# A change to a kernel

A Trainium2 kernel in raw Bass. Each change is traced through the code before it is run; then its result is given, and at the end why.

## The inputs

From the reference program:

~~~python
D_MODEL = 1024
BATCH = 1
SEQ = 512
DEPTH = 1
DEC_BATCH = 8
DEC_SEQ = 4
PAST_LEN = 2048
PAGE_SIZE = 128
HEAD_DIM = 64
N_MLSTM_HEADS = 8
N_NSA_HEADS = 8
N_KV_HEADS = 2
GQ = N_NSA_HEADS // N_KV_HEADS
MLSTM_W = N_MLSTM_HEADS * HEAD_DIM
NSA_W = N_NSA_HEADS * HEAD_DIM
MIX_WIDTH = MLSTM_W + NSA_W
KV_W = N_KV_HEADS * HEAD_DIM
MLSTM_CHUNK = 64
MLSTM_CONV = 4
CMP_BLOCK = 32
SEL_BLOCK = 64
SEL_TOPK = 16
WINDOW = 512
NSA_QBLOCK = 64
N_BUCKETS = 32
MAX_DISTANCE = 128
D_FF = 2688
FFN_CONV = 3
ALPHA = (2.0 * DEPTH) ** 0.25
BETA = (8.0 * DEPTH) ** -0.25
LN_EPS = 1e-5
IN_SIZES = (2 * MLSTM_W, MLSTM_W, MLSTM_W, N_MLSTM_HEADS, N_MLSTM_HEADS,
            NSA_W, KV_W, KV_W, KV_W, KV_W, KV_W, KV_W, 3 * N_NSA_HEADS)
IN_WIDTH = sum(IN_SIZES)
kernel_name = "hymba_mlstm_nsa_convffn_decode_step"
~~~

The reference program's inputs, by name, type and shape:

~~~text
x_prompt: float32 [1, 512, 1024]
x_sample: float32 [8, 4, 1024]
cache_nsa_kv: float32 [160, 128, 4, 2, 64]
cache_win_kv: float32 [8, 512, 2, 2, 64]
state_mlstm_c: float32 [8, 8, 64, 64]
state_mlstm_n: float32 [8, 8, 64]
state_mlstm_m: float32 [8, 8]
state_mlstm_conv: float32 [8, 3, 1024]
state_ffn_conv: float32 [8, 2, 5376]
page_table: int32 [8, 16]
w_in: float32 [1024, 3368]
b_in: float32 [3368]
mlstm_conv_w: float32 [4, 1024]
mlstm_conv_b: float32 [1024]
mlstm_norm_w: float32 [512]
nsa_pool_w: float32 [2, 32, 2]
rel_bias: float32 [32, 8]
w_out: float32 [1024, 1024]
ln1_w: float32 [1024]
ln1_b: float32 [1024]
w_up: float32 [1024, 5376]
b_up: float32 [5376]
ffn_conv_w: float32 [3, 5376]
ffn_conv_b: float32 [5376]
w_down: float32 [2688, 1024]
b_down: float32 [1024]
ln2_w: float32 [1024]
ln2_b: float32 [1024]
~~~

## The kernel

This version passes the check below. Parts that the changes do not touch are left out, as marked.

~~~python
import math
from contextlib import ExitStack
import numpy as np
import concourse.bass as bass
from concourse import mybir
F32 = mybir.dt.float32
F32R = mybir.dt.float32r
I32 = mybir.dt.int32
ALU = mybir.AluOpType
ACT = mybir.ActivationFunctionType
AX = mybir.AxisListType.X
D = 1024
KD = D // 128
T = 512
QT = T // 128
NB, TS = 8, 4
# ... lines 17 to 21 left out
H, HD = 8, 64
# ... lines 23 to 36 left out
PAIRS, LAG = QT * 2 * GQ, 2
# ... lines 38 to 49 left out
Z_MQ, Z_MK, Z_MO, Z_MV = 11, 15, 19, 23
# ... lines 51 to 61 left out
C32, NC32 = table(("trib", 32), ("selend", 32), ("selb", 8), ("bm", 8), ("maskb", 32),
# ... lines 63 to 68 left out
def constants():
# ... lines 70 to 91 left out
    d = {"trib": same & (r[:, None] <= r[None, :]),
         "selend": same & (r[:, None] % 4 == 3),
         "selb": r[:, None] == 4 * np.arange(8)[None, :],
         "bm": r[:, None] // 4 == np.arange(8)[None, :],
# ... lines 96 to 163 left out
def layer(nc, a):
    with ExitStack() as ctx:
# ... lines 166 to 180 left out
        xt, zt, wring, whi_f, mixt, arena = (sb(*t) for t in large("", F32))
# ... lines 182 to 213 left out
        def k32(name):
            n, w = C32[name]
            return c32[:, n:n + w]
# ... lines 217 to 223 left out
        tv = arena[:, 0:2080].rearrange("p (i h c) -> p i h c", i=QT, h=H)
        tk = arena[:, 2080:4640].rearrange("p (i c) -> p i c", i=QT + 1)
        tkv = arena[:, 4640:7200].rearrange("p (i k c) -> p i k c", i=QT + 1, k=4)
# ... lines 227 to 250 left out
        tvs = gfx[0:32, 0:512]
# ... lines 252 to 259 left out
        wvs = zt[0:32, Z_MQ, 0:512]
        wks = zt[0:32, Z_MQ + 1, 0:512]
# ... lines 262 to 326 left out
        x_hi, x_lo, m_hi, m_lo = sem("x_hi"), sem("x_lo"), sem("m_hi"), sem("m_lo")
# ... lines 328 to 343 left out
        sd_in, sd_pe, sd_dve, sd_x, sd_e, sd_at = (sem(n) for n in ("sd_in", "sd_pe", "sd_dve", "sd_x", "sd_e", "sd_at"))
        sd_int, sd_iv, sd_hn, sd_vx, sd_u, sd_cn = (sem(n) for n in ("sd_int", "sd_iv", "sd_hn", "sd_vx", "sd_u", "sd_cn"))
        sd_end, sd_qz, sd_qm, sd_sc, sd_cm = (sem(n) for n in ("sd_end", "sd_qz", "sd_qm", "sd_sc", "sd_cm"))
# ... lines 347 to 395 left out
        def bc(ap, n):
            return ap.unsqueeze(len(ap.shape)).broadcast_to(list(ap.shape) + [n])
# ... lines 398 to 437 left out
        def mixed_low(dve, n):
            hi, f, lo = mix_piece(n)
            dve.wait_ge(m_hi, n + 1)
            low(dve, lo, f, hi).then_inc(m_lo, 1)
# ... lines 442 to 517 left out
        def _(sp):
# ... lines 519 to 566 left out
            sp.wait_ge(ml_s, QT)
            sp.dma_start(n0, a["n0"]).then_inc(sd_in, 16)
            sp.wait_ge(ml_ce, QT)
            sp.dma_start(a["out_c_p"], carried[:, QT % 2]).then_inc(st_cp, 16)
# ... lines 571 to 574 left out
            sp.wait_ge(sd_dve, 4)
            sp.dma_start(a["out_m_s"], s32[:, 24:32]).then_inc(stored, 16)
            load_weights(I_OUT + RING)
            sp.wait_ge(sd_end, 2)
            sp.dma_start(a["out_n_s"], n0).then_inc(st_n, 16)
            load_weights(I_OUT + RING + 1)
            sp.wait_ge(sd_cn, 4)
            sp.dma_start(a["out_c_s"], ctv).then_inc(st_cs, 16)
            load_weights(I_OUT + RING + 2)
            sp.wait_ge(st_cs, 16)
            sp.dma_start(hf, a["hf"]).then_inc(consts, 16)
            for i in range(I_OUT + RING + 3, len(ITEMS)):
                load_weights(i)
                if i == I_UP + RING:
                    sp.wait_ge(stored, 64)
                b = i - I_UP - RING
                if 0 <= b < NB:
                    sp.dma_start(a["out_win_s"][b], a["win"][b, TS:, :]).then_inc(stored, 16)
            sp.wait_ge(f_last, UP)
            sp.dma_start(a["out_fconv"], fc).then_inc(stored, 16)
            for m in range(KD):
                sp.wait_ge(ln_y, m + 1)
                sp.dma_start(a["out_y"][:, m, :], xt[:, m, :]).then_inc(stored, 16)
            sp.wait_ge(stored, 16 * (5 + NB + KD))
            for s in (st_cp, st_n, st_cs):
                sp.wait_ge(s, 16)
        @block.gpsimd
        def _(pool):
            pool.memset(uq[:, :, 0:3], 0.0).then_inc(prep, 1)
            pool.memset(ga[:, 0:T], 1.0).then_inc(prep, 1)
            pool.memset(gl[:, :], 0.0).then_inc(gl_set, 1)
            pool.wait_ge(gl_set, 1)
            pool.memset(gl[32:40, :], 1.0)
            pool.memset(gl[96:104, :], 1.0).then_inc(gl_set, 1)
            pool.wait_ge(gl_set, 2)
            pool.memset(qb, 0.0).then_inc(nd_z, 1)
            issued = [0]
            pool.wait_ge(xin[KD // 2 - 1], 16)
            for i in range(-SG, 0):
                stream_keys(pool, mybir.EngineType.Pool, 1, 0, i)
                issued[0] += 1
            pool.wait_ge(consts, NCONST)
            for n in range(ZT):
                for _, (g, i, h) in HALVES[n]:
                    stream(pool, mybir.EngineType.Pool, 1, issued, g, i, h)
            pool.wait_ge(nd_s, SETS * GROUPS)
            pool.memset(rows, 0.0).then_inc(gl_set, 1)
            pool.wait_ge(gl_set, 3)
            for s in range(2):
                for q in range(2):
                    pool.tensor_copy(by_block(rows[64 * q:64 * q + 8, s]),
                                     bc(by_head(ident[0:8, 0:8])[:, q], 128)).then_inc(ml_rc, 1)
            pool.wait_ge(g_rdy, 1)
            pool.tensor_copy(gl[64:72, 0:T], gi[:, 0:T]).then_inc(ml_rc, 1)
            pool.wait_ge(ml_rc, 5)
            def masked_rows(c):
                if c >= 2:
                    pool.wait_ge(ml_d, c - 1)
                    pool.wait_ge(ml_wv, c + 1)
                for q in range(2):
                    last = pool.tensor_tensor(by_block(rows[64 * q + 32:64 * q + 40, c % 2]),
                                              gm_neg[:, 128 * c:128 * c + 128].unsqueeze(1).broadcast_to([8, 4, 128]),
                                              bc(by_head(ident[32:40, 32:40])[:, q], 128), ALU.mult)
                last.then_inc(ml_r, 1)
                pool.wait_ge(ml_r, c + 1)
            for c in range(2):
                masked_rows(c)
            pool.wait_ge(w_used, ZT)
            pool.memset(tv[:, :, :, HD:HD + 1], 1.0).then_inc(prep, 1)
            pool.memset(scp, 0.0).then_inc(prep, 1)
            pool.wait_ge(g_em, 1)
            pool.wait_ge(prep, 3)
            pool.wait_ge(tok_k_ev, 2 * (QT + 1))
            pool.wait_ge(stored, 16 * 3)
            for i in range(QT):
                pool.wait_ge(tok_v_ev, i + 1)
                pool.tensor_tensor(wv[:, i, :, :], tv[:, i, :, :], bc(emp[:, 64 + 8 * i:72 + 8 * i], HD + 1),
                                   ALU.mult).then_inc(ml_wv, 1)
                if i >= 2:
# ... lines 654 to 659 stand in the diff
            for t in range(4):
                c3 = ctv[:, t, :].rearrange("p (b e) -> p b e", b=NB)
                pool.tensor_tensor(c3, c3, bc(scb[:, 8 * t:8 * t + 8], HD), ALU.mult).then_inc(sd_cm, 1)
            pool.wait_ge(sd_end, 2)
            pool.wait_ge(consts, NCONST + 16)
            pool.memset(uf[:, :, 0:2], 0.0).then_inc(prep, 1)
            for n in range(UP):
                pool.wait_ge(f_u, n + 1)
                pool.tensor_copy(fc[:, n, 0:2], uf[:, n % 4, 512:514])
                pool.tensor_copy(fc[:, n, 2:18].rearrange("p (b t) -> p b t", b=NB),
                                 by_sequence(uf, n, 6)[:, :, 4:6]).then_inc(f_last, 1)
        @block.scalar
        def _(act):
            def link(ins):
                step(act, "act", ins)
            act.dma_start(col[:, :], a["cols"]).then_inc(consts, 16)
            def x_high(k):
                act.wait_ge(xin[k // 2], 16)
                high(act, arena_hi[:, k, :], xt[:, k, :]).then_inc(x_hi, 1)
            for k in range(2):
                x_high(k)
            split_hi(act, 0)
            for k in range(2, KD):
                x_high(k)
            split_hi(act, 1)
            def silu(n):
                act.wait_ge(conv_done, n + 1)
                t = tq[:, n % 2, :]
                act.activation(zt[:, Z_MQ + n, 0:T], t[:, 0:T], ACT.Silu)
                act.activation(zt[:, Z_MQ + n, T:NT].rearrange("p (b t) -> p b t", b=NB),
                               by_sequence(tq, n, 7)[:, :, 0:TS], ACT.Silu).then_inc(silu_done, 1)
            def conv_rows(m):
                n = Z_MQ + m
                if m == 0:
                    act.wait_ge(prep, 1)
                if m >= 2:
                    act.wait_ge(conv_done, m - 1)
                u = uq[:, m % 2, :]
                us = u[:, 515:571].rearrange("p (b t) -> p b t", b=NB)
                act.activation(us[:, :, 0:3], hm[:, m, :].rearrange("p (b t) -> p b t", b=NB), ACT.Copy)
                act.activation(u[:, 3:515].rearrange("p (c t) -> p c t", c=2), q4[n % 2][:, :, 0:HALF],
                               ACT.Identity, bias=vec("b_in", n))
                act.activation(us[:, :, 3:7], q4[n % 2][:, 1, HALF:HALF + NS].rearrange("p (b t) -> p b t", b=NB),
                               ACT.Identity, bias=vec("b_in", n)).then_inc(z_act, 1)
            def sigmoid_rows(n):
                if n == Z_G:
                    dst, src, b = gsig[:, :], q4[n % 2][G_N:G_N + 24], vec("b_in", n, G_N, G_N + 24)
                else:
                    dst, src, b = zt[:, n, :], q4[n % 2], vec("b_in", n)
                act.activation(dst[:, 0:T].rearrange("p (c t) -> p c t", c=2), src[:, :, 0:HALF],
                               ACT.Sigmoid, bias=b)
                act.activation(dst[:, T:NT], src[:, 1, HALF:HALF + NS], ACT.Sigmoid, bias=b).then_inc(z_act, 1)
            def bundle(*name):
                act.wait_ge(nd_t, BUNDLE[name] + 1)
                return bank[5 + TURN[name] % 2]
            def keys_t(g, i):
                t, n = bundle("keys", g, i), SETS * g + (i + SG) // SG
                if n >= 1:
                    act.wait_ge(nd_s, n)
                act.activation(skt[i % SG], t, ACT.Copy).then_inc(nd_te, 1)
            def new_scores(g):
                t = bundle("new_scores", g)
                if g >= 1:
                    act.wait_ge(rel_out, 16)
                    act.wait_ge(nw_p, g)
                act.activation(score[:, g, PAST:SCW], t[:, 0:32], ACT.Copy)
                act.activation(sw[:, 512:544], t[:, 32:64], ACT.Copy).then_inc(nd_te, 1)
            def new_values():
                t = bundle("new_values")
                act.activation(vnt.rearrange("p k c -> p (k c)"), t[0:32, 0:256], ACT.Copy).then_inc(nd_te, 1)
            def compressed(p):
                act.wait_ge(pg_used, SG * PAGES * (p + 1))
                c = bank[4].rearrange("p (s e c) -> p s e c", s=SG, e=2)
                act.activation(craw, c[:, :, 0, :].unsqueeze(2).broadcast_to([128, SG, 2, HD]), ACT.Copy)
# ... lines 734 to 797 left out
            for n in range(ZT):
# ... lines 799 to 820 left out
                if TAIL - H <= n < TAIL:
                    act.wait_ge(rel_out, 16)
                    h = n - TAIL + H
                    act.dma_start(relrow.ap()[h], relone.ap()[h].unsqueeze(0).broadcast_to([128, NREL])).then_inc(rel_out, 16)
# ... lines 825 to 832 left out
            def token_columns(i):
                n = 128 if i < QT else NS
                act.wait_ge(tok_t, 3 * i + 2)
                act.activation(tk[0:n, i, :], bank[3][0:n, :], ACT.Copy, scale=QS).then_inc(tok_k_ev, 1)
# ... lines 837 to 861 left out
            for m in range(PAIRS + LAG):
# ... lines 863 to 869 left out
                if 2 < m < 4 * QT + 2 and m % 4 == 3:
# ... lines 871 to 880 left out
                if m == 20:
                    act.wait_ge(ml_s, QT)
# ... lines 883 to 889 left out
            act.wait_ge(ml_n, QT)
            act.activation(var[:, :], var[:, :], ACT.Sqrt, bias=epsc[:, :], scale=1.0 / HD).then_inc(ml_sd, 1)
            act.wait_ge(np_mx, QT)
# ... lines 893 to 900 left out
            act.wait_ge(sd_pe, 5)
# ... lines 902 to 905 left out
            act.wait_ge(sd_end, 1)
# ... lines 907 to 994 left out
            for c in range(QT):
# ... lines 996 to 1005 left out
        def _(dve):
# ... lines 1007 to 1056 left out
            def gate_maxima():
# ... lines 1058 to 1060 left out
                dve.tensor_tensor(ga[:, 512:544].rearrange("p (c h) -> p c h", h=H), bc(gm[:, 127:T:128], H),
                                  ident[0:8, 0:8].unsqueeze(1).broadcast_to([8, QT, H]), ALU.mult)
# ... lines 1063 to 1074 left out
            def table_rows():
# ... lines 1076 to 1082 left out
                for g in range(GROUPS):
                    dve.tensor_tensor(biasn[:, g, :].rearrange("p (b t) -> p b t", b=NB),
                                      bank[4][:, 0:TS].unsqueeze(1).broadcast_to([128, NB, TS]),
                                      k128("maskn")[:, 32 * g:32 * g + 32].rearrange("p (b t) -> p b t", b=NB), ALU.add)
                dve.tensor_copy(biasc, bank[4][:, 4:68])
            def sample_queries():
# ... lines 1089 to 1096 left out
                link(dve.tensor_tensor(gtmp.rearrange("p (n h) -> p n h", h=H),
                                       bank[7][:, 0:48].rearrange("p (n h) -> p n h", h=H),
                                       k128("headmask").unsqueeze(1).broadcast_to([128, 6, H]), ALU.mult))
# ... lines 1100 to 1148 left out
            def select(p):
# ... lines 1150 to 1157 left out
                for u in range(QUADS):
                    s3 = score[:, p, 512 * u:512 * u + 512].rearrange("p (n c) -> p n c", n=8)
                    dve.tensor_tensor_reduce(out=s3, in0=s3, in1=bc(left[:, 8 * u:8 * u + 8], PAST // NBLK), scale=1.0,
# ... lines 1161 to 1234 left out
            def token_columns(i):
                dve.wait_ge(tok_t, 3 * i + 1)
                if i < QT:
                    dve.tensor_copy(tv[:, i, :, 0:HD], bank[2].rearrange("p (h c) -> p h c", h=H)).then_inc(tok_v_ev, 1)
                else:
                    dve.tensor_copy(tvs, bank[2][0:NS, :]).then_inc(tok_v_ev, 1)
            def cmp_scores(i):
# ... lines 1242 to 1253 left out
                dve.tensor_tensor(v, v, bc(cmx, n), ALU.subtract).then_inc(np_cx, 1)
            def cmp_probs(i):
# ... lines 1256 to 1261 left out
                dve.tensor_tensor(v, v, bc(gsc, 4 * i + 4), ALU.mult).then_inc(np_cp, 1)
# ... lines 1263 to 1287 left out
            def decay(c):
                dve.wait_ge(ml_d, c + 1)
                dve.tensor_tensor(by_block(wx), by_block(q4[1].rearrange("p b c -> p (b c)")),
                                  causal.unsqueeze(1).broadcast_to([128, H, 128]), ALU.min).then_inc(ml_x, 1)
            def by_token_row(c0, n, t):
                return q4[1][:, :, c0:c0 + n].rearrange("p q (t e) -> p q t e", t=t)
            def carry(c):
# ... lines 1295 to 1300 left out
                link(dve.tensor_tensor(comb, by_token_row(0, 260, 4), bc(by_head(emp[:, 96 + 8 * c:104 + 8 * c]), HD + 1),
                                       ALU.mult))
                link(dve.tensor_tensor(made, kept, bc(rescale[:, 4 * c:4 * c + 4].rearrange("p (b t) -> p b t", b=2), HD + 1),
# ... lines 1304 to 1310 left out
            def divided(c):
# ... lines 1312 to 1323 left out
                ins = dve.tensor_tensor(hv, num[:, :, :, 0:HD], bc(r, HD), ALU.mult)
# ... lines 1325 to 1329 left out
            def centred_heads(c):
                hv, s8 = hc[:, c, :, :], s4[:, 0:8]
                link(dve.tensor_reduce(s8, hv, AX, ALU.add))
                link(dve.scalar_tensor_tensor(out=hv, in0=bc(s8, HD), scalar=-1.0 / HD, in1=hv,
# ... lines 1334 to 1344 left out
            for g in range(GROUPS):
                dve.tensor_copy(mixt[:, 4:8, T + 16 * g:T + 16 * g + 16], mixd[:, g])
            dve.wait_ge(prep, 3)
            dve.wait_ge(tb_in, 16)
            for m in range(PAIRS + 2):
                i, c = m // 8, m % 8
                if c == 3 and i >= 1:
                    mixed(i - 1)
                if m < PAIRS:
                    logits(m)
                if 1 <= m <= PAIRS:
                    gated(m - 1)
                if m < 2:
                    for n in ((0, 1, 2), (3, 4))[m]:
                        token_columns(n)
                if m == 2:
                    dve.wait_ge(np_kv, 1)
                    dve.tensor_tensor(vblk, bank[7][:, 0:HD].unsqueeze(1).broadcast_to([128, H, HD]),
                                      bc(k128("hblk"), HD), ALU.mult).then_inc(np_kvs, 1)
                if m < PAIRS and c == 4:
                    cmp_scores(i)
                if m < PAIRS and c == 6:
                    cmp_probs(i)
                if 2 <= m < 4 * QT + 2:
                    mlstm[(m - 2) % 4]((m - 2) // 4)
                if 6 <= m < 4 * QT + 6 and m % 4 == 2:
                    centred_heads((m - 6) // 4)
                if 6 <= m < 4 * QT + 6 and m % 4 == 3:
                    head_variance((m - 7) // 4)
                if m == 21:
                    mixed_low(dve, 0)
                if m in (23, 25):
                    out_split_lo(dve, (m - 23) // 2)
                if m == 29:
                    mixed_low(dve, 1)
            dve.wait_ge(sd_qz, 1)
            dve.tensor_copy(qm[:, :, :, 0:TS], zt[:, Z_MQ:Z_MQ + 4, T:NT].rearrange("p t (b q) -> p t b q", b=NB)) \
                .then_inc(sd_qm, 1)
            mixed(QT - 1)
            dve.wait_ge(ml_sd, 1)
            link(dve.reciprocal(var[:, :], var[:, :]))
            dve.tensor_tensor(hc[:, :, :, :].rearrange("p j h d -> p (j h) d"),
                              hc[:, :, :, :].rearrange("p j h d -> p (j h) d"), bc(var[:, :], HD),
                              ALU.mult).then_inc(ml_hn, 1)
            mixed_low(dve, 2)
            for t in range(4):
                dve.wait_ge(ml_t, t + 1)
                dve.scalar_tensor_tensor(out=mixt[:, t, 0:T], in0=bank[4 + t % 2], scalar=vec("norm_w", t),
                                         in1=zt[:, Z_MO + t, 0:T], op0=ALU.mult, op1=ALU.mult).then_inc(ml_mx, 1)
            s = lambda c: s32[:, 8 * c:8 * c + 8]
            F_, G_, M_, MT, X1, X3, X4, XN, WI, WKE, SCE, EM, DN, QN, T1, VS = (s(c) for c in range(16))
            dve.wait_ge(sd_pe, 1)
            link(dve.tensor_copy(F_, bank[7][0:32, 0:8]))
            link(dve.tensor_tensor(G_, gcol[0:32, 72:80], F_, ALU.subtract))
            g3 = gd.rearrange("p (h s) -> p h s", h=H)
            w3 = gmk.rearrange("p (h s) -> p h s", h=H)
            dve.tensor_tensor(g3, bc(G_, 32), ident[0:32, 0:32].unsqueeze(1).broadcast_to([32, 8, 32]),
                              ALU.mult).then_inc(sd_dve, 1)
            dve.wait_ge(sd_pe, 2)
            link(dve.tensor_tensor(w3, bank[7][0:32, 64:320].rearrange("p (h s) -> p h s", h=H),
                                   k32("maskb").unsqueeze(1).broadcast_to([32, 8, 32]), ALU.add))
            link(dve.tensor_reduce(M_, w3, AX, ALU.max))
            dve.tensor_tensor(M_, M_, m0, ALU.max).then_inc(sd_dve, 1)
            dve.wait_ge(sd_dve, 2)
            dve.tensor_tensor(w3, w3, bc(M_, 32), ALU.subtract).then_inc(sd_x, 1)
            link(dve.tensor_tensor(MT, F_, M_, ALU.add))
            dve.tensor_tensor(X1, m0, M_, ALU.subtract)
            dve.tensor_scalar(XN, MT, -1.0, None, ALU.mult)
            dve.wait_ge(sd_pe, 4)
            dve.tensor_tensor(X3, G_, bank[7][0:32, 8:16], ALU.subtract)
            dve.tensor_tensor(X4, m0, bank[7][0:32, 8:16], ALU.subtract).then_inc(sd_x, 1)
            dve.wait_ge(sd_e, 1)
            dve.wait_ge(sd_pe, 3)
# ... lines 1418 to 1428 stand in the diff
                    dve.wait_ge(sd_u, h - 3)
                dve.tensor_tensor(vexp[:, h % 4, :].rearrange("p (b e) -> p b e", b=NB),
                                  wvs[:, HD * h:HD * h + HD].unsqueeze(1).broadcast_to([32, NB, HD]),
                                  bc(k32("bm"), HD), ALU.mult).then_inc(sd_vx, 1)
            dve.tensor_reduce(DN, aa.rearrange("p (h s) -> p h s", h=H), AX, ALU.add)
            q8 = tmp[:, 0, :].rearrange("p (h b) -> p h b", h=H)
            link(dve.tensor_tensor(q8, bank[5][0:32, 256:320].rearrange("p (h b) -> p h b", h=H),
                                   k32("bm").unsqueeze(1).broadcast_to([32, 8, 8]), ALU.mult))
# ... lines 1437 to 1444 stand in the diff
                wi = WI.rearrange("p (t c) -> p c t", c=2)[:, c]
                dve.tensor_tensor(out, bank[1 - c][0:32, 256 * c:256 * c + 256].rearrange("p (t d) -> p t d", t=4), bc(wi, HD),
                                  ALU.mult).then_inc(sd_iv, 1)
            dve.wait_ge(sd_iv, 2)
            dve.wait_ge(sd_pe, 6)
            link(dve.tensor_tensor(hcs, inter, bank[6][0:32, :].rearrange("p (h d) -> p h d", h=H), ALU.add))
            dve.wait_ge(sd_dve, 5)
            link(dve.tensor_scalar(T1, DN, -1.0, None, ALU.mult))
            link(dve.tensor_tensor(T1, T1, DN, ALU.max))
            link(dve.tensor_tensor(T1, T1, EM, ALU.max))
            link(dve.reciprocal(T1, T1))
            link(dve.tensor_tensor(hcs, hcs, bc(T1, HD), ALU.mult))
            link(dve.tensor_reduce(T1, hcs, AX, ALU.add))
            link(dve.scalar_tensor_tensor(out=hcs, in0=bc(T1, HD), scalar=-1.0 / HD, in1=hcs,
# ... lines 1459 to 1464 stand in the diff
                dve.tensor_copy(scb[p].rearrange("p (t b) -> p t b", t=4),
                                bank[7][p, 320:384].rearrange("p (t c b) -> p c t b", t=4, c=2)[:, c]).then_inc(sd_sc, 1)
            link(dve.tensor_copy(sc8[:, :], bank[7][0:8, 384:392]))
# ... lines 1468 to 1487 stand in the diff
                dve.wait_ge(sd_u, 2 * t + 2)
                dve.tensor_tensor(ctv[:, t, :], ctv[:, t, :], bank[6 + t % 2], ALU.add).then_inc(sd_cn, 1)
            def residual(base, m):
                t = xt[:, m, :]
                if base == 0:
                    if m == 0:
                        dve.wait_ge(xin2, 16 * KD)
                    else:
                        link(dve.scalar_tensor_tensor(out=t, in0=t, scalar=ALPHA, in1=norm_rows[0][0], op0=ALU.mult,
                                                      op1=ALU.subtract))
                else:
                    link(dve.tensor_tensor(t, raw_lo[:, m, 0:NT].bitcast(F32), raw_hi[:, m, 0:NT].bitcast(F32), ALU.add))
                    link(dve.tensor_tensor(t, t, rstd, ALU.mult))
                    link(dve.scalar_tensor_tensor(out=t, in0=mean, scalar=vec("ln1_w", m), in1=t, op0=ALU.mult,
                                                  op1=ALU.subtract))
                    link(dve.tensor_scalar(t, t, -ALPHA, var[:, m:m + 1], ALU.mult, ALU.add))
                    if m >= 1:
                        link(dve.tensor_tensor(t, t, norm_rows[1][0], ALU.subtract))
            def added(base, m):
                dve.wait_ge(w_used, I_OUT + m + 1 if base == 0 else I_DOWN + DOWN_PARTS * (m + 1))
                t = xt[:, m, :]
                t2, p = t[:, 0:T].rearrange("p (c t) -> p c t", c=2), q4[(m + 1) % 2]
                if base == 0 and m == 0:
                    dve.scalar_tensor_tensor(out=t2, in0=t2, scalar=ALPHA, in1=p[:, :, 0:HALF], op0=ALU.mult, op1=ALU.add)
                    dve.scalar_tensor_tensor(out=t[:, T:NT], in0=t[:, T:NT], scalar=ALPHA, in1=p[:, 1, HALF:HALF + NS],
                                             op0=ALU.mult, op1=ALU.add).then_inc(ln_d, 1)
                else:
                    dve.tensor_tensor(t2, t2, p[:, :, 0:HALF], ALU.add)
                    dve.tensor_tensor(t[:, T:NT], t[:, T:NT], p[:, 1, HALF:HALF + NS], ALU.add).then_inc(ln_d, 1)
            def first_shifted(base):
                dve.wait_ge(ln_act, act_stat(base // KD, "shift"))
                dve.wait_ge(ln_d, unshifted(base // KD))
                dve.tensor_tensor(xt[:, 0, :], xt[:, 0, :], norm_rows[base // KD][0], ALU.subtract).then_inc(ln_d, 1)
                dve.wait_ge(ln_d, shifted_rows(base // KD, 0))
            def sums(base, m):
                dve.wait_ge(ln_d, shifted_rows(base // KD, m))
                total = norm_rows[base // KD][1]
                link(dve.tensor_tensor(total, total, xt[:, m, :], ALU.add))
            def sums_of_squares(base, m):
                dve.wait_ge(ln_q, base + m + 1)
                squares, sq_m = norm_rows[base // KD][2:4]
                dve.tensor_tensor(squares, squares, sq_m, ALU.add).then_inc(ln_a, 1)
                dve.wait_ge(ln_a, (KD - 1) * (base // KD) + m)
            def raw_low(m):
                dve.wait_ge(rw_hi, m + 1 if m == 0 else m + 2)
                dve.scalar_tensor_tensor(out=raw_lo[:, m, 0:NT], in0=xt[:, m, :], scalar=vec("ln1_w", m),
                                         in1=raw_hi[:, m, 0:NT].bitcast(F32), op0=ALU.mult,
                                         op1=ALU.subtract).then_inc(rw_lo, 1)
            def variance(n):
                dve.wait_ge(ln_pe, pe_stat(n, "tokens"))
                link(dve.tensor_copy(var[:, 8:13], bank[6][:, 0:5]))
                link(dve.tensor_tensor(var[:, 8:13], var[:, 8:13], var[:, 8:13], ALU.mult))
                dve.tensor_tensor(tok5[:, :], bank[7][:, 0:5], var[:, 8:13], ALU.subtract).then_inc(ln_dve, 1)
            def inverse(n):
                dve.wait_ge(ln_act, act_stat(n, "root"))
                if n == 1:
                    dve.reciprocal(tok5[:, :], tok5[:, :]).then_inc(ln_dve, 1)
                    return
                link(dve.reciprocal(tok5[:, :], tok5[:, :]))
                dg = scaled[0]
                dve.tensor_tensor(by_block(dg[:, 0:T]), ident.unsqueeze(1).broadcast_to([128, 4, 128]),
                                  bc(tok5[:, 0:4], 128), ALU.mult)
                dve.tensor_tensor(dg[:, T:NT], ident[:, 128 - NS:128], tok5[:, 4:5].broadcast_to([128, NS]),
                                  ALU.mult).then_inc(ln_dve, 1)
            for m in range(KD):
                if m == 1:
                    first_shifted(0)
                    link(dve.tensor_copy(norm_rows[0][1], xt[:, 0, :]))
                    dve.wait_ge(rw_hi, 2)
                    for c, name in ((NT, "ln1_w"), (NT + 1, "ln1_b")):
                        low(dve, raw_lo[:, :, c], col[:, COL[name][0]:COL[name][0] + KD], raw_hi[:, :, c])
                    raw_low(0)
# ... lines 1560 to 1660 left out
        def _(pe):
# ... lines 1662 to 1791 left out
            def outputs_compressed(p):
                copied("importance", p)
                for s in range(SG):
                    output(s, ptc, vcs[:, s, :].unsqueeze(1).broadcast_to([128, NG, HD]))
# ... lines 1796 to 1872 left out
            for n in range(ZT):
# ... lines 1874 to 1884 left out
                def gates_turned():
                    pe.wait_ge(rel_sb, 1)
                    pe.wait_ge(g_rdy, 1)
                    for i in range(QT):
# ... lines 1889 to 1895 left out
                    for i in range(QT + 1):
                        c = 128 if i < QT else NS
                        mm = pe.transpose(b6[0:c, 96 + 24 * i:120 + 24 * i], gsig[:, 128 * i:128 * i + c], ident[0:24, 0:24])
                    mm.then_inc(g_tr, 1)
                if n == 5:
                    pe.wait_ge(g_col, 1)
                    for g in range(GROUPS):
                        mm = pe.matmul(bank[7][:, 24 * g:24 * g + 24], k32("rowsel")[:, 128 * g:128 * g + 128],
# ... lines 1904 to 1916 left out
            def unused_products(b, n):
                for _ in range(n):
                    pe.matmul(bank[b], xt_r[:, KD - 1, 104:232], xt_r[:, KD - 1, 232:488].unsqueeze(1).broadcast_to([128, 2, 256]), start=True, stop=True)
            def token_columns(i):
                n = 128 if i < QT else NS
# ... lines 1922 to 1929 left out
            def cmp_keys_and_values():
                pe.wait_ge(tok_v_ev, QT + 1)
                pe.wait_ge(tok_k_ev, 2 * QT + 2)
                pe.wait_ge(g_col, 1)
                for i in range(QT):
                    for g in range(NG):
                        p = slice(64 * g, 64 * g + 64)
                        pe.matmul(b6[p, 4 * i:4 * i + 4], tkv[:, i, 0, p], wkey[:, g, :], start=True, stop=True)
                        mm = pe.matmul(b7[p, 0:HD], wrep[:, g, 16 - 4 * i:80 - 4 * i], tkv[:, i, 1, p], start=(i == 0), stop=(i == QT - 1))
# ... lines 1939 to 1998 left out
            def exponents(c):
# ... lines 2000 to 2002 left out
                else:
                    pe.wait_ge(tok_v_ev, QT + 1)
                    pe.wait_ge(tok_k_ev, 2 * QT + 2)
# ... lines 2006 to 2009 left out
            def states(c):
                pe.wait_ge(ml_x, c + 1)
                pe.wait_ge(ml_wv, c + 1)
                for t in range(4):
                    for q in range(2):
                        h, at = 2 * t + q, 260 + 65 * (t % 2)
                        mm = pe.matmul(bank[2 + t // 2][64 * q:64 * q + 64, at:at + 65], tk[:, c, HD * h:HD * h + HD],
# ... lines 2017 to 2040 left out
            def out_products(m, ks, c):
                cols = (slice(0, HALF), slice(HALF, NT))[c]
                out = q4[(m + 1) % 2][:, c, 0:cols.stop - cols.start]
                for k in ks:
                    wh = out_whi[m][k // 4][:, 128 * (k % 4):128 * (k % 4) + 128]
                    wl = wring_r[:, (I_OUT + m) % RING, 128 * k:128 * k + 128]
                    hi, lo = mix_hi[1 - k // 4][:, k % 4, cols], mixt_lo[:, (k + 4) % KD, cols]
                    for n, (w, x) in enumerate(((wh, hi), (wh, lo), (wl, hi))):
                        mm = pe.matmul(out, w, x, start=(k == 0 and n == 0), stop=(k == KD - 1 and n == 2),
                                       skip_group_check=True)
                return mm
            mlstm = (exponents, states, scores, values)
            for m in range(PAIRS + LAG + 1):
                i, c = m // 8, m % 8
                if m == 27:
                    pe.wait_ge(m_lo, 1)
                    pe.wait_ge(w_lo, I_OUT + 1)
                if m in (27, 28):
                    out_products(0, (2 * m - 54, 2 * m - 53), 0)
# ... lines 2060 to 2062 left out
                if m > PAIRS:
                    out_products(1, (2 * (m - PAIRS) - 2, 2 * (m - PAIRS) - 1), 0)
                if m < PAIRS:
                    scores_n(m)
                if m == 0:
                    for n in range(3):
                        token_columns(n)
                if m == 1:
                    for n in range(3, QT + 1):
                        unused_products(4, (3, 9)[n - 3])
                        token_columns(n)
                    unused_products(4, 3)
                    cmp_keys_and_values()
                if 2 <= m < 4 * QT + 2:
                    mlstm[(m - 2) % 4]((m - 2) // 4)
                if m >= 8 and c == 2:
                    cmp_values(i - 1)
                if m >= LAG + 1:
                    values_n(m - LAG - 1)
                if LAG <= m < PAIRS + LAG:
                    transposed(m - LAG)
                if m < PAIRS and c == 3:
                    cmp_scores(i)
                if m < PAIRS and c == 7:
                    cmp_transposed(i)
            half = lambda h: slice(64 * (h % 2), 64 * (h % 2) + 64)
            pe.wait_ge(sd_qm, 1)
            pe.wait_ge(sd_in, 48)
            for t in range(4):
                for b in range(NB):
                    for c in range(2):
                        at = 256 * c + HD * t
                        mm = pe.matmul(bank[1 - c][0:32, at:at + HD],
                                       qm[half(c), t].rearrange("p b x -> p (b x)")[:, 32 * b:32 * b + 32],
                                       ctv[half(c), t, HD * b:HD * b + HD], start=(c == 0 and t == 0 and b == 0),
                                       stop=(b == NB - 1), skip_group_check=True)
                        if t == 3 and b == NB - 1:
                            mm.then_inc(sd_int, 1)
            pe.wait_ge(np_mx, QT)
            pe.wait_ge(ml_hn, 1)
            pe.wait_ge(np_te, NG * PAIRS)
            for t in range(4):
                if t >= 2:
                    pe.wait_ge(ml_mx, t - 1)
                for j in range(QT):
                    mm = pe.transpose(bank[4 + t % 2][:, 128 * j:128 * j + 128],
                                      hc[:, j, 2 * t:2 * t + 2, :].rearrange("p h d -> p (h d)"), ident)
                mm.then_inc(ml_t, 1)
            b7, b5, b4 = bank[7], bank[5], bank[4]
            pe.matmul(b7[0:32, 0:8], k32("trib"), gcol[0:32, 80:88], start=True, stop=True).then_inc(sd_pe, 1)
            pe.wait_ge(m_lo, 3)
            out_products(0, range(4), 1)
            pe.wait_ge(sd_dve, 1)
            pe.matmul(b7[0:32, 64:320], ones[0:32, 0:32], gd, start=True, stop=True).then_inc(sd_pe, 1)
            pe.wait_ge(ml_n, QT)
            pe.wait_ge(ml_mx, 4)
            pe.wait_ge(sd_in, 48)
            for h in (0, 2, 4, 6, 1, 3, 5, 7):
                if h == 1:
                    step(pe, "pe", mm)
                q = zt[half(h), Z_MQ + h // 2, T:NT]
                pe.matmul(b5[0:32, 32 * h:32 * h + 32], q, zt[half(h), Z_MK + h // 2, T:NT], start=True, stop=True)
                mm = pe.matmul(b5[0:32, 256 + 8 * h:264 + 8 * h], q, ntv[half(h), h // 2, :], start=True, stop=True)
            mm.then_inc(sd_pe, 1)
            pe.wait_ge(sd_dve, 2)
            pe.matmul(b7[0:32, 8:16], k32("selend"), s32[:, 16:24], start=True, stop=True).then_inc(sd_pe, 1)
            pe.wait_ge(sd_dve, 3)
            for h in range(H):
                mm = pe.transpose(b4[0:32, 32 * h:32 * h + 32], aa[:, 32 * h:32 * h + 32], ident[0:32, 0:32])
            mm.then_inc(sd_pe, 1)
            pe.wait_ge(sd_at, 1)
            for h in range(H):
                mm = pe.matmul(b6[0:32, HD * h:HD * h + HD], at_sb[:, 32 * h:32 * h + 32],
                               tvs[:, HD * h:HD * h + HD], start=True, stop=True)
            mm.then_inc(sd_pe, 1)
# ... lines 2138 to 2145 stand in the diff
                if t >= 2:
                    pe.wait_ge(sd_cn, t - 1)
                pe.matmul(bank[6 + t % 2][half(h), :], tk[0:32, QT, HD * h:HD * h + HD], vexp[:, h % 4, :],
                          start=True, stop=True).then_inc(sd_u, 1)
            def decode_rows():
                pe.wait_ge(sd_hn, 2)
                for t in range(4):
                    mm = pe.transpose(b4[:, 32 * t:32 * t + 32], hcs[:, 2 * t:2 * t + 2, :].rearrange("p h d -> p (h d)"),
                                      ident[0:32, 0:32])
                mm.then_inc(sd_pe, 1)
            def average(src, out, first=True, last=True):
                pe.matmul(out[:, 0, 0:HALF], avg, src[:, 0:HALF], start=first, stop=last)
                return pe.matmul(out[:, 1, 0:HALF + NS], avg, src[:, HALF:NT], start=first, stop=last)
            def token_means(src, out, first=True, last=True):
                for j, t in enumerate((0, 128, 256, 384, NT - 128)):
                    mm = pe.matmul(out[:, j:j + 1], src[:, t:t + 128], avg[:, 0:1], start=(first and j == 0), stop=last,
                                   skip_group_check=True)
                return mm
            def first_mean(n):
                pe.wait_ge(ln_d, unshifted(n))
                average(xt[:, 0, :], q4[2]).then_inc(ln_pe, 1)
            def means():
                pe.wait_ge(ln_a, KD - 1)
                token_means(norm_rows[0][1], bank[6])
                average(norm_rows[0][1], q4[2]).then_inc(ln_pe, 1)
                token_means(norm_rows[0][2], bank[7]).then_inc(ln_pe, 1)
            def spread(n):
                if n == 0:
                    pe.wait_ge(ln_dve, 2)
                else:
                    pe.wait_ge(ln_act, 7)
                pe.matmul(bank[6], ones, scaled[0][:, 0:T], start=True, stop=True)
                pe.matmul(bank[7][:, 0:NS], ones, scaled[0][:, T:NT], start=True, stop=True).then_inc(ln_pe, 1)
            def first_tiles():
                pe.wait_ge(m_lo, 7)
                out_products(0, range(4, KD), 0)
                pe.wait_ge(sd_iv, 2)
                out_products(1, range(4, KD), 0)
# ... lines 2184 to 2196 stand in the diff
                state_update(5)
            def out_tile(m):
                if m == 2:
                    pe.wait_ge(ln_d, unshifted(0))
                if m >= 3:
                    pe.wait_ge(ln_d, shifted_rows(0, m - 2))
                project(q4[(m + 1) % 2], I_OUT + m, 1, lambda n: mix_hi[1 - n // 4][:, n % 4, :], lambda n: mixt_lo[:, (n + 4) % KD, :],
                        KD, None, [(3, state_update, (6,)), (3, state_update, (7,))] if m == 2 else ())
            def down_tile(m):
                if m == 2:
                    pe.wait_ge(ln_d, unshifted(1))
                elif m >= 3:
                    pe.wait_ge(ln_d, shifted_rows(1, m - 2))
                else:
                    pe.wait_ge(f_u, UP - 1 + m)
                project(q4[(m + 1) % 2], I_DOWN + DOWN_PARTS * m, DOWN_PARTS, f_hi_of, by_k(zt_lo), KP,
                        f_lo if m == 0 else None, [(3, first_mean, (1,))] if m == 1 else ())
            first_tiles()
            for m in range(2, KD):
                out_tile(m)
            for n in range(UP):
                if n < 2:
                    pe.wait_ge(ln_d, shifted_rows(0, KD - 2 + n))
                else:
                    pe.wait_ge(f_u, n - 1)
                project(q4[(n + 1) % 2], I_UP + n, 1, by_k(raw_hi), by_k(raw_lo), KD, rw_lo if n == 0 else None,
                        {0: [(4, means, ())], 1: [(2, spread, (0,))]}.get(n, ()), NT + 2)
            for m in range(KD):
                down_tile(m)
            pe.wait_ge(ln_a, 2 * KD - 3)
            total, squares = norm_rows[1][1:3]
            average(total, q4[2], last=False).then_inc(ln_pe, 1)
            pe.wait_ge(ln_d, shifted_rows(1, KD - 1))
            average(xt[:, KD - 1, :], q4[2], first=False).then_inc(ln_pe, 1)
            pe.wait_ge(ln_a, 2 * KD - 2)
            token_means(total, bank[6])
            pe.wait_ge(ln_a, 2 * KD - 1)
            token_means(squares, bank[7]).then_inc(ln_pe, 1)
            spread(1)
def feature_columns():
    groups = [2 * 512, 512, 512, 8, 8, 512] + [128] * 6 + [24]
    start = np.cumsum([0] + groups)
    qk, v, o, i, f, nq = start[0:6]
    gates = [-1] * 128
    gates[G_I:G_I + 8] = range(i, i + 8)
    gates[G_F:G_F + 8] = range(f, f + 8)
    gates[G_N:G_N + 24] = range(start[12], start[12] + 24)
    tiles = [gates]
    tiles += [[nq + HD * (g * GQ + j) + d for g in range(NG) for d in range(HD)] for j in range(GQ)]
    ck, cv, sk, sv, wk, wv = start[6:12]
    tiles += [list(range(c, c + 128)) for c in (sk, wk, sv, wv, ck, cv)]
    tiles += [list(range(qk + 128 * n, qk + 128 * n + 128)) for n in range(8)]
    tiles += [list(range(o + 128 * n, o + 128 * n + 128)) for n in range(4)]
    tiles += [list(range(v + 128 * n, v + 128 * n + 128)) for n in range(4)]
    return np.array(tiles)
def take(w, tiles):
    out = np.zeros(w.shape[:-1] + tiles.shape, w.dtype)
    out[..., tiles >= 0] = w[..., tiles[tiles >= 0]]
    return out
def pieces(w, kt):
    k, n, _ = w.shape
    w = w.reshape(k // (128 * kt), kt, 128, n, 128).transpose(3, 0, 2, 1, 4)
    return np.ascontiguousarray(w.reshape(-1, 128, kt * 128))
def columns(v):
    return v.reshape(-1, 128).T
def lay_out(i):
    f = np.float32
    g = {k: np.asarray(v) for k, v in i.items()}
    o = {}
    x = np.concatenate([g["x_prompt"].reshape(T, D), g["x_sample"].reshape(NS, D)], 0)
    o["xt"] = x.T.reshape(KD, 128, NT).transpose(1, 0, 2)
    tiles = feature_columns()
    up = np.array([[128 * (n // 2) + 128 * FT * (n % 2) + c for c in range(128)] for n in range(UP)])
# ... lines 2270 to 2341 left out
~~~

## The check

Each version is built for the chip and then run in the instruction-level simulator with its race detector on. The run must end, and the outputs must be finite and agree with the reference within bounds. A version can fail by a data race, a semaphore race, a deadlock, NaN or inf, wrong values, a read of memory that it has not written, or a refusal by the build. The simulator fills memory that was never written with NaN and refuses most reads of bytes that still belong to an earlier tile. The race detector takes semaphore waits and drains, with what follows from them, as order. Queue order serves between TensorE's matmuls and transposes, except in the row-tile case below; on another engine it does not order a compute instruction's write after an earlier compute instruction's read, whatever the distance. It also counts as data races, when nothing orders them, two engines on one PSUM bank and 32-partition quadrant, reads included; two matmuls from different row tiles of one tiling mode into one bank and quadrant; and two Pool instructions in which different Q7 cores both read or both write the same 16 partitions, the cores being counted from each operand's start partition. A wait on an engine's compute instruction covers its earlier compute instructions. Most reads of SBUF or PSUM bytes last written under another tensor's name are refused, padding included.

## Change 1, to the kernel above

~~~diff
--- before.py
+++ after.py
@@ -654,6 +654,9 @@
                     masked_rows(i)
             pool.wait_ge(np_s, PAIRS)
             pool.memset(qm, 0.0).then_inc(sd_qz, 1)
+            pool.wait_ge(m_lo, 3)
+            for n in range(3, 7):
+                mixed_low(pool, n)
             pool.wait_ge(sd_sc, 2)
             pool.wait_ge(sd_in, 48)
             pool.wait_ge(sd_int, 2)
@@ -1418,11 +1421,7 @@
             dve.scalar_tensor_tensor(out=aa, in0=bank[5][0:32, 0:256], scalar=QS, in1=gmk,
                                      op0=ALU.mult, op1=ALU.mult).then_inc(sd_dve, 1)
             dve.tensor_tensor(gd[:, 0:64].rearrange("p (h b) -> p h b", h=H), bc(SCE, NB),
-                              k32("selb").unsqueeze(1).broadcast_to([32, H, NB]), ALU.mult)
-            dve.tensor_tensor(wvs.rearrange("p (h d) -> p h d", h=H), tvs.rearrange("p (h d) -> p h d", h=H),
-                              bc(WKE, HD), ALU.mult)
-            dve.tensor_tensor(wks.rearrange("p (h d) -> p h d", h=H), tk[0:32, QT, :].rearrange("p (h d) -> p h d", h=H),
-                              bc(WKE, HD), ALU.mult).then_inc(sd_dve, 1)
+                              k32("selb").unsqueeze(1).broadcast_to([32, H, NB]), ALU.mult).then_inc(sd_dve, 1)
             dve.wait_ge(sd_dve, 4)
             def expand(h):
                 if h >= 4:
@@ -1437,8 +1436,6 @@
             link(dve.tensor_reduce(QN, q8, AX, ALU.add))
             link(dve.tensor_tensor(QN, QN, WI, ALU.mult))
             dve.tensor_tensor(DN, DN, QN, ALU.add).then_inc(sd_dve, 1)
-            for n in range(3, 7):
-                mixed_low(dve, n)
             for c in range(2):
                 dve.wait_ge(sd_int, c + 1)
                 out = inter.rearrange("p (t c) d -> p c t d", c=2)[:, c]
@@ -1459,6 +1456,10 @@
                                           op0=ALU.mult, op1=ALU.add))
             link(dve.tensor_tensor(sqs, hcs, hcs, ALU.mult))
             dve.tensor_reduce(VS, sqs, AX, ALU.add).then_inc(sd_hn, 1)
+            dve.tensor_tensor(wvs.rearrange("p (h d) -> p h d", h=H), tvs.rearrange("p (h d) -> p h d", h=H),
+                              bc(WKE, HD), ALU.mult)
+            dve.tensor_tensor(wks.rearrange("p (h d) -> p h d", h=H), tk[0:32, QT, :].rearrange("p (h d) -> p h d", h=H),
+                              bc(WKE, HD), ALU.mult).then_inc(sd_dve, 1)
             dve.wait_ge(sd_pe, 7)
             for c in range(2):
                 p = slice(64 * c, 64 * c + 64)
@@ -1468,20 +1469,22 @@
             dve.wait_ge(sd_at, 2)
             link(dve.reciprocal(VS, VS))
             dve.tensor_tensor(hcs, hcs, bc(VS, HD), ALU.mult).then_inc(sd_hn, 1)
-            dve.wait_ge(sd_pe, 9)
+            dve.wait_ge(sd_pe, 8)
             for t in range(4):
                 last = dve.scalar_tensor_tensor(out=mixt[:, t, T:NT], in0=bank[4][:, 32 * t:32 * t + 32],
                                                 scalar=vec("norm_w", t), in1=zt[:, Z_MO + t, T:NT],
                                                 op0=ALU.mult, op1=ALU.mult)
             last.then_inc(sd_end, 1)
+            dve.wait_ge(m_lo, 7)
             mixed_low(dve, 7)
+            dve.wait_ge(sd_dve, 6)
             split_lo(dve, I_OUT + 2)
             for h in range(4):
                 expand(h)
             dve.wait_ge(sd_in, 48)
             n3 = n0.rearrange("p (h d) -> p h d", h=H)
             link(dve.tensor_tensor(n3, n3, bc(sc8[:, :], HD), ALU.mult))
-            dve.wait_ge(sd_pe, 8)
+            dve.wait_ge(sd_pe, 9)
             dve.tensor_tensor(n3, n3, bank[5][0:8, :].rearrange("p (h d) -> p h d", h=H), ALU.add).then_inc(sd_end, 1)
             def state_added(t):
                 dve.wait_ge(sd_cm, t + 1)
@@ -2138,8 +2141,6 @@
             pe.wait_ge(sd_dve, 4)
             pe.matmul(b7[:, 320:384], ones[0:32, :], gd[:, 0:64], start=True, stop=True)
             pe.matmul(b7[0:8, 384:392], k32("selb"), s32[:, 80:88], start=True, stop=True).then_inc(sd_pe, 1)
-            pe.wait_ge(sd_dve, 5)
-            pe.matmul(b5[0:8, :], k32("bm"), wks, start=True, stop=True).then_inc(sd_pe, 1)
             def state_update(h):
                 t = h // 2
                 pe.wait_ge(sd_vx, h + 1)
@@ -2184,13 +2185,15 @@
                 decode_rows()
                 pe.wait_ge(m_lo, KD)
                 out_products(0, range(4, KD), 1).then_inc(w_used, 1)
+                pe.wait_ge(sd_dve, 6)
+                pe.matmul(b5[0:8, :], k32("bm"), wks, start=True, stop=True).then_inc(sd_pe, 1)
+                out_products(1, range(4), 1)
                 state_update(0)
                 state_update(1)
-                pe.wait_ge(sd_end, 2)
-                out_products(1, range(4), 1)
                 state_update(2)
                 state_update(3)
                 out_products(1, (4, 5), 1)
+                pe.wait_ge(sd_end, 2)
                 first_mean(0)
                 out_products(1, (6, 7), 1).then_inc(w_used, 1)
                 state_update(4)
~~~

### Trace

1. The hunks, in order.
 - Pool: after `memset(qm)` it gains `wait_ge(m_lo, 3)` and `mixed_low(pool, n)` for n = 3..6 (m_hi, m_lo, mixt, mixt_lo).
 - DVE: wvs/wks leave the fourth `sd_dve` group, and `gd` carries that increment.
 - DVE: `mixed_low` 3..6 goes.
 - DVE: wvs/wks return after `sd_hn` 1, with a new `sd_dve` increment.
 - DVE: the decode rows wait for `sd_pe` 8; `m_lo` 7 and `sd_dve` 6 waits are added; n3 waits for `sd_pe` 9.
 - PE: the wks matmul into bank 5 leaves its early place.
 - PE: it returns after `out_products(0, range(4, KD), 1)` behind `sd_dve` 6, and `wait_ge(sd_end, 2)` moves down to just before `first_mean(0)`.

2. Counts of `sd_dve`: g3 1, M_ 2, aa 3, gd 4, DN 5, wks 6. SP waits for 4 before storing `s32[:, 24:32]` (MT); MT is written before aa, so 4 still covers it. PE waits for 4 before reading gd and `s32[:, 80:88]` (SCE), both ready. DVE's `wait_ge(sd_dve, 5)` still means DN.

3. Counts of `sd_pe`: trib 1, gd broadcast 2, b5 scores 3, selend 4, aa transposes 5, b6 values 6, b7 scales 7, `decode_rows` 8, wks product 9. DVE reads bank 4 after 8 and bank 5 after 9, so the swapped thresholds match. The printed ACT wait is 5, unchanged.

4. Does `m_lo` become a semaphore race? DVE adds 1, 2, 3; Pool starts behind `wait_ge(m_lo, 3)` and adds 4..7; DVE adds 8 only after `dve.wait_ge(m_lo, 7)`. PE's waits for 3, 7 and KD each have one possible set of increments. Closed by those two waits.

5. Is Pool legal and ordered for pieces 3..6? `low(dve, lo, f, hi)` subtracts a high part from SBUF data; its body is left out, but no PSUM operand appears. `m_hi` n+1 must follow ACT's read of the mixt rows, which follow `ml_mx`, which follows `ml_t`. A wait on a PE instruction covers earlier PE reads, so older readers of the lo storage are covered through ACT. Pool's own reads of tv carry `ml_wv`, which PE awaited in `states`. The Trainium skill's GPSIMD page warns that consecutive Pool instructions are no barrier between cores; each piece writes fresh rows from other engines' data, so none reads a preceding Pool output. Whether lo shares bytes with DVE's decode scratch is in left-out lines.

6. Pool's delay: can it close a cycle? Pool needs m_hi 7. The old DVE needed the same count before sd_iv and sd_hn, so ACT's high parts cannot depend on those. Pool then waits for `sd_sc` 2, supplied by DVE after `sd_pe` 7, which PE gives before `first_tiles`. PE waits m_lo 7 (Pool), then sd_iv 2 (DVE), then `sd_hn` 2 (DVE after `sd_pe` 7 and `sd_at` 2). DVE waits `sd_pe` 8, sets sd_end 1, waits m_lo 7, then piece 7 gives m_lo 8. PE proceeds. No cycle.

7. PE tail: `sd_dve` 6 was given before `sd_hn` 2. The wks matmul gives 9. `state_update(0..3)` need sd_vx 1..4; `expand(0..3)` has no sd_u wait and precedes DVE's wait for 9. PE then waits `sd_end` 2, given by n3 after 9 and sd_in 48. It closes.

8. PSUM. Bank 5: aa and q8 read it before DN's increment, so `sd_dve` 6 covers both. Bank 1: `out_products(1, range(4), 1)` starts there with k = 0; the decode inter product for c = 0 was read under sd_iv 2, already awaited. Bank 7: `state_update(2)` writes it after sd_vx 3, which DVE gives after the scb and sc8 copies. Bank 6: the hcs addition is linked before that too. Banks 4 and 5 in `first_mean(0)`, taking q4[2] as that pair: n3's read is covered by the moved `sd_end` 2 wait, and the mixt read by sd_end 1 before it. No conflict.

9. wvs/wks later: do their sources survive? `tk[0:32, QT]` is still read by state updates, so it lives. WKE is column 9 of s32; T1 and VS are columns 14 and 15. `tvs` is `gfx[0:32, 0:512]`; formerly its last PE read was `sd_pe` 6, and hcs and sqs are now written before the DVE read. Their addresses are left out, so an overlap cannot be shown. The destination wvs was already live across hcs and sqs in the old order, and wks could be read by PE while hcs was written, so neither overlaps hcs. `expand` reads wvs after `wait_ge(sd_dve, 6)`: ordered.

10. The printed lines show no fault. The riskiest new access is Pool's write of mixt_lo pieces 3..6, closed by `m_hi` n+1 and the `m_lo` 3 and 7 waits; a smaller risk is unseen reuse of tvs or of the lo storage. A pass is the forecast.

Verdict before the run: it passes the check (chance of passing: 72 in 100).

### Result

The version passed the check. It also gave the right result on a Trainium2 chip.

## Why change 1 passed

A near version failed with a data race:

~~~text
RaceCondition: Single-core race (core 0)
READ(arena) without proper synchronization with prior op WRITE(arena) which is DVE instruction #631, but this READ is only synchronized with DVE instructions through #630.
Prior Instruction I-7196 : DVE TensorScalarPtr wait:S[sd_pe]>=3 out=[dt.float32@arena_set+9300:[[11296, 32], [1, 256]]] in=[dt.float32@q2_set+512:[[1024, 32], [1, 256]], 0.125, dt.float32@arena_set+10580:[[11296, 32], [1, 256]]] op0=AluOpType.mult reverse0=False op1=AluOpType.mult reverse1=False apply_transpose=False is_tensor_scalar_addr=False is_scalar_tensor_tensor=True is_tensor_tensor_scan=False negate_second_output=False  update:S[sd_dve]++1
[cut]
~~~

From that version to this one:

~~~diff
--- before.py
+++ after.py
@@ -1423,4 +1423,5 @@
             dve.tensor_tensor(gd[:, 0:64].rearrange("p (h b) -> p h b", h=H), bc(SCE, NB),
                               k32("selb").unsqueeze(1).broadcast_to([32, H, NB]), ALU.mult).then_inc(sd_dve, 1)
+            dve.wait_ge(sd_dve, 4)
             def expand(h):
                 if h >= 4:
~~~

The weakest point is the read of `aa` in `dve.tensor_reduce(DN, aa.rearrange("p (h s) -> p h s", h=H), AX, ALU.add)`. DVE writes `aa` with the third `sd_dve` increment, and the `gd` product now carries the fourth. `dve.wait_ge(sd_dve, 4)` stands before the reduce. The fourth increment comes from a later DVE compute instruction, and by the check's rule a wait on an engine's compute instruction covers its earlier compute instructions, so `aa` is covered.

The wait looks spare once `wvs` and `wks` are computed later and DVE reads `wvs` behind `dve.wait_ge(sd_dve, 6)`, but it still serves `aa`. The near version differs only by lacking it. Its message names the `aa` product, I-7196: it waits for `sd_pe` 3, reads bank 5 with 0.125, writes 256 elements on 32 partitions and increments `sd_dve`. A read of arena was synchronized only through #630, while the write is #631. The message does not print the reader; it is likely the DN reduce. PE's transposes of `aa` wait for `sd_dve` 3.

The later `dve.wait_ge(sd_dve, 5)` cannot help, since it follows the reduce. The Trainium skill's VectorE page also says that DRAIN does not make a same-engine read-after-write safe, though it reports that one intervening DVE op removed the stale reads it measured.

The trace in hindsight. The forecast was right. Steps 2, 3, 6, 7 and 8 decided it by recounting `sd_dve`, `sd_pe`, the waits and the banks. Step 2 lists the increments and the waits for 4 by SP and PE, but leaves out DVE's own `dve.wait_ge(sd_dve, 4)`, the line on which the `aa` read rests; the reasons are therefore incomplete. Step 10 named Pool's writes of the low pieces as the riskiest, not this read. Steps 5 and 9 rested on left-out lines, the body of `low` and the addresses of hcs, sqs and the low storage. The pass settles for the checker that these do not conflict in this version, and the separately reported chip run gave the right result.

To carry over. When producers are moved out of a group that ends in a semaphore increment, list every later same-engine read or write that the following wait still orders, here the DN reduce of `aa`, before treating that wait as spare.
